# A change to a kernel

A Trainium2 kernel in raw Bass. Each change is traced through the code before it is run; then its result is given, and at the end why.

## The inputs

From the reference program:

~~~python
D_MODEL = 1024
BATCH = 1
SEQ = 256
DEPTH = 2
CHUNK = 64
N_A_LAYERS = DEPTH // 2
N_B_LAYERS = DEPTH - N_A_LAYERS
GMLP_BLOCK = 128
GMLP_WIDTH = D_MODEL
GMLP_GROUPS = 8
GMLP_GROUP_DIM = GMLP_WIDTH // GMLP_GROUPS
N_HEADS = 16
HEAD_DIM = D_MODEL // N_HEADS
LEFT_CHUNKS = 8
BAND = (LEFT_CHUNKS + 1) * CHUNK
PAD = LEFT_CHUNKS * CHUNK
REL_CLIP = 128
REL_SIZE = 2 * REL_CLIP + 1
D_FF = ((8 * D_MODEL // 3 + 127) // 128) * 128
CONV_WIDTH = 3
EPS = 1e-6
NEG_INF = -1e30
PLE_DIM = 256
SB_HEADS = 8
SB_HEAD_DIM = 64
SB_WIDTH = SB_HEADS * SB_HEAD_DIM
RW_HEADS = 8
RW_HEAD_DIM = 64
RW_WIDTH = RW_HEADS * RW_HEAD_DIM
RW_DECAY_LORA = 64
RW_AAA_LORA = 64
RW_GATE_LORA = 160
RW_GN_EPS = 64e-5
RW_IN = 3 * RW_WIDTH + RW_DECAY_LORA + RW_AAA_LORA + RW_GATE_LORA
HYB_IN = 3 * SB_WIDTH + RW_IN
HYB_OUT = SB_WIDTH + RW_WIDTH
MLA_HEADS = 16
MLA_NOPE = 64
MLA_ROPE = 32
MLA_V = 64
MLA_Q_RANK = 384
MLA_KV_RANK = 256
MLA_DOWN = MLA_Q_RANK + MLA_KV_RANK + MLA_ROPE
def setup_inputs(seed=0):
    out = dict(first_inputs(seed))
    for name, value in second_inputs(seed + 1).items():
        if name != "x":
            out[name + "_2"] = value
    return out
def setup_inputs(seed=0):
    import zlib
    import numpy as np
    out = dict(_drawn_inputs(seed))
    spreads = {}
    factors = {'a_v_norm_g': 5.007,
     'a_b_s': 7.592,
     'kv_norm_g': 8.0,
     'b_norm_g': 8.0,
     'f_conv_b': 5.26,
     'ffn_conv_b_2': 8.0,
     'ple_gate_norm_2': 5.866,
     'rw_a0_2': 4.227,
     'rw_k_k_2': 2.999,
     'rw_ln_w_2': 3.168,
     'rw_ln_b_2': 8.0,
     'mla_q_norm_2': 8.0,
     'mla_kv_norm_2': 5.198}
    for name, (base, spread) in spreads.items():
        noise = np.random.default_rng([zlib.crc32(name.encode()), seed]).standard_normal(out[name].shape)
        drawn = base * np.exp(spread * noise) if base else spread * noise
        out[name] = __import__('jax').numpy.asarray(drawn.astype(out[name].dtype))
    for name, factor in factors.items():
        out[name] = (out[name] * factor).astype(out[name].dtype)
    return out
~~~

## The kernel

This version passes the check below. Parts that the changes do not touch are left out, as marked.

~~~python
from contextlib import ExitStack
import numpy as np
import concourse.bass as bass
from concourse import mybir
F32 = mybir.dt.float32
F32R = mybir.dt.float32r
I32 = mybir.dt.int32
ALU = mybir.AluOpType
ACT = mybir.ActivationFunctionType
AX_X = mybir.AxisListType.X
P = 128
T = 256
D = 1024
KD = D // P
FF = 2816
KF = FF // P
PAIRS = KF // 2
CHUNK = 16 * P
RING = 4
AHEAD = 3
EPS = 1e-6
GN_EPS = 64e-5
NEG = -1e30
HCON = 6 * 128 + 6 * 64
HEADS = 16
RBLK = 4
RCH = 64
NRCH = T // RCH
MLA_SCALE = 96 ** -0.5
DECAY = -float(np.exp(np.float64(-0.5)))
_PLAN = [("gm_u", 2), ("gm_v", 4), ("gm_w", 2), ("gm_o", 4), ("up0", 22), ("dn0", 11),
         ("at_k", 4), ("at_q", 4), ("at_v", 4), ("at_o", 4), ("up1", 22), ("dn1", 11),
         ("hy", 14), ("hy_o", 4), ("up2", 22), ("dn2", 11), ("pl_p0", 1), ("pl_g0", 4),
         ("ml_d", 3), ("ml_k", 2), ("ml_v", 1), ("ml_q", 3), ("ml_o", 4),
         ("up3", 22), ("dn3", 11), ("pl_p1", 1), ("pl_g1", 4)]
C0, NCH = {}, 0
for _name, _n in _PLAN:
    C0[_name] = NCH
    NCH += _n
_VECS = [("a_norm", 8), ("a_vnorm", 8), ("kv_norm", 8), ("b_norm", 8), ("f_norm0", 8), ("f_norm1", 8),
         ("cw0", 132), ("cw1", 132), ("cb0", 44), ("cb1", 44), ("fin1", 8),
         ("at_norm0", 8), ("at_norm1", 8), ("ff_norm0", 8), ("ff_norm1", 8),
         ("cw2", 66), ("cw3", 66), ("cb2", 22), ("cb3", 22),
         ("pl_norm0", 8), ("pl_norm1", 8), ("pl_gnorm0", 8), ("pl_gnorm1", 8),
         ("rw_mu", 15), ("rw_a0", 4), ("rw_kk", 4), ("rw_ka", 4), ("rw_rk", 4), ("rw_lnw", 4), ("rw_lnb", 4),
         ("q_norm", 3), ("c_norm", 2), ("fin2", 8),
         ("eps", 1), ("gn_eps", 1), ("freq", 1), ("turn", 1), ("phase", 1), ("ln256", 1)]
VC, NV = {}, 0
# ... lines 49 to 66 stand in the diff
def source(c):
    if c < 2:
        return c + 4
    if c < 6:
        return c - 2
    if C0["at_q"] <= c < C0["at_q"] + 4:
        return c + 4
    if C0["at_v"] <= c < C0["at_v"] + 4:
        return c - 4
    if c in (C0["hy"] + 9, C0["hy"] + 10):
        return 2 * C0["hy"] + 19 - c
    if C0["ml_d"] <= c < C0["ml_d"] + 3:
        return C0["ml_d"] + (c - C0["ml_d"] + 1) % 3
    if C0["ml_k"] <= c < C0["ml_q"]:
        return c + 3
    if C0["ml_q"] <= c < C0["ml_o"]:
        return c - 3
    return c
LOOPED = ((2, C0["at_q"] // RING), ((C0["at_o"] + RING - 1) // RING, (C0["hy"] + 9) // RING),
          ((C0["hy"] + 10) // RING + 1, C0["ml_d"] // RING),
          ((C0["ml_o"] + RING - 1) // RING, NCH // RING), (NCH, NCH))
BY_ACT = (0, 1, 2, 8, 9, 11, 13, 12, 14, 15, 16, 17, 19, 20, 21)
BY_DVE = (3, 4, 5, 6, 7, 8, 10, 14, 16, 18)
EVACS = {4: 2}
MADE_AT = {12: 13, 13: 12, 10: 11, 11: 10}
def build(nc, stream, x_t, vecs, wst, bsp, rel, hyc, w0, lora, mlc, pos, p_t, out):
    with ExitStack() as ctx:
        def sem(name):
            return ctx.enter_context(nc.semaphore(name))
        def sb(name, shape, dt=F32, where=ctx):
            return where.enter_context(nc.sbuf_tensor(name, shape, dt))
        raw = [sb(f"raw{i}", [P, CHUNK]) for i in range(RING)]
        w_hi = [sb(f"w_hi{i}", [P, CHUNK], F32R) for i in range(RING)]
        sb("lo_offset", [P, 32])
        w_lo = [sb(f"w_lo{i}", [P, CHUNK], F32R) for i in range(RING)]
        hT = sb("hT", [P, KD, T])
        vec = sb("vec", [P, NV])
        eye_ones = sb("eye_ones", [P, 2 * P])
        rs = sb("rs", [P, T])
# ... lines 106 to 110 left out
        with ExitStack() as ph:
            xt = sb("xt", [P, KD, T], where=ph)
            xA = sb("xA", [P, KD, 2, T], F32R, ph)
# ... lines 114 to 153 left out
            stats, heads_out = (at_st, ml_st), (xA, xB)
# ... lines 155 to 180 left out
        ps = ctx.enter_context(nc.psum_tensor("ps", [P, 8, 512], F32))
        eye, ones = eye_ones[:, 0:P], eye_ones[:, P:2 * P]
        def half(bank, h):
            return ps[:, bank, T * h:T * h + T]
# ... lines 185 to 201 left out
        chunk_used = sem("chunk_used")
# ... lines 203 to 205 left out
        h_updated = sem("h_updated")
        sq_made = sem("sq_made")
        ss_summed = sem("ss_summed")
        sq_added = sem("sq_added")
        sq_folded = sem("sq_folded")
        rs_made = sem("rs_made")
        gate_half, tail_sq = sem("gate_half"), sem("tail_sq")
# ... lines 213 to 217 left out
        raw_hi = sem("raw_hi")
        raw_lo = sem("raw_lo")
        raw_scaled = sem("raw_scaled")
        dve_own = sem("dve_own")
        act_own = sem("act_own")
# ... lines 223 to 276 left out
        def early_tile(n):
            return xB if n in (N_FF1, N_HY, N_ML) else xA
# ... lines 279 to 289 left out
        class Chunk:
            def __init__(self, first, it=None):
                self.first, self.it, self.slot = first, it, first % RING
            def count(self, more):
                return self.first + more if self.it is None else self.it * RING + (self.first + more)
            def landed(self):
                n = 16 * (self.first // RING + 1)
                return n if self.it is None else self.it * 16 + n
            def ahead(self):
                if self.it is None and self.first + AHEAD >= NCH:
                    return None
                return Chunk(self.first + AHEAD, self.it)
# ... lines 302 to 306 left out
        def wait_up(eng, g):
            if g in ends_chunk:
                eng.wait_ge(chunk_used, ends_chunk[g] + 1)
# ... lines 310 to 312 left out
        def _(sp):
# ... lines 314 to 341 left out
            for b in range(4):
                sp.wait_ge(xt_made, FINAL_XT + b + 1)
# ... lines 344 to 346 left out
        def _(pool):
# ... lines 348 to 361 left out
            pool.wait_ge(h_updated, 8)
# ... lines 363 to 377 left out
            pool.wait_ge(h_updated, 16)
            pool.dma_start(hcon[:], hyc[:, 2 * P:]).then_inc(hy_landed, 16)
            pool.dma_start(w0b, bass.AP(w0.tensor, 0, [[0, P], [1, 512]])).then_inc(hy_landed, 16)
            pool.wait_ge(x_lo_made, 5 * (OUT_HY + 1))
            pool.dma_start(lora_w[:], lora).then_inc(lora_landed, 16)
            add_squares(N_FF2)
            pool.wait_ge(h_updated, 20)
# ... lines 385 to 388 left out
            add_squares(N_PL0)
            add_squares(N_ML)
            add_squares(N_FF3)
            pool.wait_ge(h_updated, 32)
            pool.dma_start(pl_in[:], p_t[1]).then_inc(p_landed, 16)
            add_squares(N_PL1)
            add_squares(N_FIN2)
        @block.scalar
        def _(act):
            own = Own(act, act_own)
            def split_hi(c):
# ... lines 400 to 402 left out
                at_least(act, chunk_used, c.count(1 - RING))
# ... lines 404 to 413 left out
            def square(n, b, preload=True):
                if b == 0 and preload:
                    nc.scalar.preload_act_table_set("natural_log_exp_and_others")
                act.wait_ge(h_updated, 4 * (n - 1) + b + 1)
# ... lines 418 to 425 left out
            def root_norm(n):
                act.wait_ge(ss_summed, n + 1)
                inverse_root(rs[:], half(4, 0), D, rs_made)
# ... lines 429 to 432 left out
            def round_x(o, dst):
                for u in range(len(UNITS)):
                    round_unit(o, dst, u)
# ... lines 436 to 443 left out
            def ffn(f, n):
# ... lines 445 to 460 left out
                def pair(q, par, cu, cg, first=False, second=False):
# ... lines 462 to 467 left out
                    if both:
                        act.wait_ge(chunk_used, cu.count(1))
                        if first:
                            act.wait_ge(raw_scaled, SCALED_AT[n] + 1)
# ... lines 472 to 479 left out
                    act.wait_ge(chunk_used, cg.count(1))
                    if first:
                        act.wait_ge(raw_scaled, SCALED_AT[n] + 2)
# ... lines 483 to 508 left out
            def exponent(a, m):
                act.wait_ge(max_made, KD * a + m + 1)
                pr, st = probs[a][m % 3], stats[a]
                for i in range(2):
                    for t, (lo, hi) in enumerate(((0, P), (P, 384))):
# ... lines 514 to 558 left out
            def gelu(g):
                act.wait_ge(chunk_used, g + 1)
# ... lines 561 to 565 left out
                else:
                    act.wait_ge(raw_scaled, g + 1 if g < 2 else g - 3)
# ... lines 568 to 582 left out
            for u in range(4):
                round_unit(OUT_GATED, xB, u)
            gelu(7)
            round_unit(OUT_GATED, xB, 4)
            split_and_square("gm_o", N_FF0)
            round_x(OUT_FF0, xB)
# ... lines 589 to 593 left out
            round_x(OUT_KV, xB)
            early = EARLY[N_AT][1]
            for g in range(1, early):
                split_hi(Chunk(C0["at_k"] + g).ahead())
            def qkv_copy(g):
                act.wait_ge(chunk_used, C0["at_k"] + g + 1)
# ... lines 600 to 607 left out
            for g in range(5):
                if g >= early:
                    split_hi(Chunk(C0["at_k"] + g).ahead())
                else:
                    act.wait_ge(raw_scaled, SCALED_AT[N_AT] + g + 1)
                qkv_copy(g)
                if g == early - 1:
                    round_x(OUT_Q, xA)
# ... lines 616 to 655 left out
            round_x(OUT_FF1, xA)
# ... lines 657 to 667 left out
            inverse_root(rs[:], rs[:], 1, rs_made)
            split_hi(Chunk(c0 + 1).ahead())
            round_x(OUT_HY, xA)
# ... lines 671 to 690 left out
            def hy_copy(g):
                act.wait_ge(chunk_used, c0 + g + 1)
                if g < EARLY[N_HY][1]:
                    act.wait_ge(raw_scaled, SCALED_AT[N_HY] + g + 1)
# ... lines 695 to 783 left out
                           (20, 7), (21, 1)):
                copy_product(i, dst)
            for b in range(2):
                act.wait_ge(g_proj, b + 1)
                nc.scalar.activation(slot[4][:, 2 * b:2 * b + 2, :],
                                     ps[:, 3, :].rearrange("p (b t) -> p b t", b=2), ACT.Copy).then_inc(g_out, 1)
            act.wait_ge(ch_y, 1)
            for b in range(2):
                nc.scalar.activation(slot[12][:, 2 * b:2 * b + 2, :],
                                     ps[:, 4 + b, :].rearrange("p (b t) -> p b t", b=2), ACT.Copy).then_inc(y_made, 1)
            for b in range(2):
                act.wait_ge(yc_made, b + 1)
                nc.scalar.activation(slot[13][:, 2 * b:2 * b + 2, :], slot[12][:, 2 * b:2 * b + 2, :],
                                     ACT.Square).then_inc(y_sq, 1)
            for b in range(2):
                act.wait_ge(y_var, b + 1)
                own.mark(nc.scalar.activation(slot[14][:, 2 * b:2 * b + 2, :],
                                              ps[:, b, :].rearrange("p (b t) -> p b t", b=2), ACT.Ln,
                                              bias=col("gn_eps")))
                own.wait()
                nc.scalar.activation(slot[14][:, 2 * b:2 * b + 2, :], slot[14][:, 2 * b:2 * b + 2, :], ACT.Exp,
                                     scale=-0.5).then_inc(y_rstd, 1)
            for b in range(2):
                act.wait_ge(ro_made, b + 1)
                nc.scalar.activation(xB[:, 4 + 2 * b:6 + 2 * b, 0, :], slot[15][:, 2 * b:2 * b + 2, :],
                                     ACT.Copy).then_inc(ro_hi, 1)
            co = C0["hy_o"]
            nc.scalar.preload_act_table_set("natural_log_exp_and_others")
            split_hi(Chunk(co + 1).ahead())
            square(N_FF2, 0, preload=False)
            split_hi(Chunk(co + 2).ahead())
            for b in range(1, 4):
                square(N_FF2, b)
            split_hi(Chunk(co + 3).ahead())
            split_hi(Chunk(co + 4).ahead())
            root_norm(N_FF2)
# ... lines 820 to 829 stand in the diff
                    else:
                        act.wait_ge(chunk_used, c0 + 1)
                    nc.scalar.activation(pl_sq[:, 2 * b:2 * b + 2, :], ps[:, b, :].rearrange("p (b t) -> p b t", b=2),
                                         ACT.Square).then_inc(e_evac, 1)
                split_hi(Chunk(c0).ahead())
                act.wait_ge(e_ss, i + 1)
                inverse_root(pl_rb[:], half(5, 1), D, e_rs)
                for g in range(4):
                    c = Chunk(c0 + 1 + g)
                    if g < 3:
# ... lines 840 to 852 stand in the diff
                                         ACT.Sigmoid).then_inc(g_on, 1)
                    if g == 3:
                        nc.scalar.preload_act_table_set("natural_log_exp_and_others")
                    for b in ((), (0,), (1,), (2, 3))[g]:
                        square(n + 1, b, preload=False)
                split_hi(c.ahead())
                root_norm(n + 1)
            ple(0)
            c0 = C0["ml_d"]
            def split_nope_hi(c):
                act.wait_ge(raw_landed[c.slot], c.landed())
                act.wait_ge(chunk_used, c.count(1 - RING))
                nc.scalar.activation(packed(w_hi[c.slot]), nope(raw[c.slot]), ACT.Copy).then_inc(hi_made, 1)
            def latent(s):
                act.wait_ge(raw_scaled, SCALED_AT[N_ML] + s + 1)
                b, n = ((2, 2), (4, 1), (0, 2))[s]
                two = ps[:, s, 0:n * T].rearrange("p (b t) -> p b t", b=n)
                nc.scalar.activation(xt[:, b:b + n, :], two, ACT.Square).then_inc(c_evac, 1)
                for k, h in ((((2, 0),), (), ((0, 0), (1, 1)))[s]):
                    nc.scalar.activation(xA[:, k, 0, :], half(s, h), ACT.Copy, scale=col("q_norm", k)).then_inc(lq_hi, 1)
                if s < 2:
                    nc.scalar.activation(xA[:, 3 + s, 0, :], half(s, 1 - s), ACT.Copy,
                                         scale=col("c_norm", s)).then_inc(kv_hi, 1)
            def latent_roots():
                act.wait_ge(c_ss, 2)
                own.mark(nc.scalar.activation(ml_tok[:, 0:2], ps[:, 4, 0:2], ACT.Ln, bias=col("eps"), scale=1.0 / 384))
                own.mark(nc.scalar.activation(ml_tok[:, 2:4], ps[:, 4, 2:4], ACT.Copy))
                own.wait()
                nc.scalar.activation(ml_tok[:, 0:2], ml_tok[:, 0:2], ACT.Exp, scale=-0.5).then_inc(c_rs, 1)
            def v_copy(i):
                wait_up(act, 8 + i)
                t, n = divmod(i, 2)
                nc.scalar.activation(ml_v[:, t, 512 * n:512 * n + 512], ps[:, V_BANK[i], :], ACT.Copy,
                                     scale=ml_tok[:, 2 + t:3 + t]).then_inc(ml_evac, 1)
            def q_copy(m):
                wait_up(act, 12 + m)
# ... lines 889 to 945 left out
            split_and_square("ml_o", N_FF3)
            round_x(OUT_FF3, xB)
            ffn(3, N_FF3)
            ple(1)
        @block.vector
        def _(dve):
# ... lines 952 to 955 left out
            def split_lo(c):
                if c is None:
                    return
                dve.wait_ge(hi_made, c.count(1))
                nc.vector.tensor_tensor(w_lo[c.slot][:], raw[c.slot][:], w_hi[c.slot][:].bitcast(F32),
                                        ALU.subtract).then_inc(lo_made, 1)
            def root(n):
                dve.wait_ge(rs_made, n + 1)
# ... lines 964 to 995 left out
            def scale_x(o, dst, gain):
                for k in range(KD):
                    nc.vector.scalar_tensor_tensor(out=xt[:, k, :], in0=hT[:, k, :],
                                                   scalar=col(gain, k), in1=rs[:],
                                                   op0=ALU.mult, op1=ALU.mult).then_inc(xt_made, 1)
                    if k in rest_after:
                        rest_x(o, dst, rest_after[k])
                rest_x(o, dst, 4)
# ... lines 1004 to 1011 left out
            def scale_early(n, i, c, bank):
                dve.wait_ge(chunk_used, c + 1)
                two = ps[:, bank, :].rearrange("p (b t) -> p b t", b=2)
                nc.vector.tensor_tensor(two, two, rs[:].unsqueeze(1).broadcast_to([P, 2, T]),
                                        ALU.mult).then_inc(raw_scaled, 1)
            def add_quarter(b, bank):
                nc.vector.tensor_tensor(hT[:, 2 * b:2 * b + 2, :], hT[:, 2 * b:2 * b + 2, :],
                                        ps[:, bank, :].rearrange("p (b t) -> p b t", b=2),
                                        ALU.add).then_inc(h_updated, 1)
            def add_projection(name, n, banks=(4, 5, 6, 7)):
                for g in range(4):
                    split_lo(Chunk(C0[name] + g).ahead())
                    dve.wait_ge(chunk_used, C0[name] + g + 1)
# ... lines 1025 to 1030 left out
            def ffn(f, n):
# ... lines 1032 to 1049 left out
                def product(q, par):
# ... lines 1051 to 1054 left out
                    else:
                        up = ps[:, 2 * par, :].rearrange("p (b t) -> p b t", b=2)
                        if isinstance(q, int) and q == 0:
                            dve.wait_ge(raw_scaled, SCALED_AT[n] + 1)
# ... lines 1059 to 1065 left out
                def pair(q, par, cu, cg, first=False, second=False):
                    product_first = second and f == 2
                    if first:
                        for i in range(2):
                            scale_early(n, i, c0 + i, i)
# ... lines 1071 to 1107 left out
                for b in range(4):
                    if b < 3:
                        dve.wait_ge(down_bank, 3 * f + b + 1)
                    else:
                        dve.wait_ge(chunk_used, d0 + PAIRS)
# ... lines 1113 to 1127 left out
            def biased_max(a, m, bias, sign, by=None):
# ... lines 1129 to 1132 left out
                for i in range(2):
                    for t, (lo, hi) in enumerate(((0, P), (P, 384))):
# ... lines 1135 to 1144 left out
            def normalise(a, m):
# ... lines 1146 to 1148 left out
                for i in range(2):
                    for t, (lo, hi) in enumerate(((0, P), (P, 384))):
# ... lines 1151 to 1179 left out
            root(N_GM)
            for g in range(2):
                scale_early(N_GM, g, g, g)
# ... lines 1183 to 1199 left out
            scale_early(N_GM, 2, 6, 2)
            for k in range(KD):
                if k == 6:
                    scale_early(N_GM, 3, 7, 3)
# ... lines 1204 to 1216 left out
                if k in rest_after:
                    rest_x(OUT_GATED, xB, rest_after[k])
            rest_x(OUT_GATED, xB, 4)
            split_lo(Chunk(7).ahead())
            add_projection("gm_o", N_FF0)
            root(N_FF0)
            scale_x(OUT_FF0, xB, "f_norm0")
            ffn(0, N_FF0)
            root(N_AT)
            refine(rs[:], half(4, 0), D, at_pr[0][:, 0, 0:T])
            scale_x(OUT_KV, xB, "kv_norm")
            early = EARLY[N_AT][1]
            def at_max(m):
                biased_max(0, m, lambda i, t: at_bias[:, 2 * m + i, P * (1 - t):T], -1.0)
            scale_early(N_AT, 0, C0["at_k"], 0)
            scale_early(N_AT, 1, C0["at_k"] + 1, 1)
            split_lo(Chunk(C0["at_k"] + 1).ahead())
            scale_early(N_AT, 2, C0["at_k"] + 2, 2)
            dve.wait_ge(x_lo_made, 5 * OUT_Q)
            scale_x(OUT_Q, xA, "b_norm")
# ... lines 1237 to 1272 left out
            root(N_FF1)
            scale_x(OUT_FF1, xA, "f_norm1")
# ... lines 1275 to 1278 left out
            link(nc.vector.scalar_tensor_tensor(out=rs[:], in0=half(4, 1), scalar=1.0 / D, in1=fin_rs[:], op0=ALU.mult,
                                                op1=ALU.mult))
            nc.vector.tensor_tensor(rs[:], rs[:], fin_rs[:], ALU.mult).then_inc(fin_mean, 1)
            split_lo(Chunk(c0).ahead())
            nc.vector.tensor_scalar(om_mu[:], col("rw_mu", 0, 15), -1.0, 1.0, ALU.mult, ALU.add).then_inc(mu_ready, 1)
            root(N_HY)
            link(nc.vector.tensor_tensor(rs[:], rs[:], fin_rs[:], ALU.mult))
            scale_x(OUT_HY, xA, "at_norm0")
# ... lines 1287 to 1318 left out
            for g in range(3):
                scale_early(N_HY, g, c0 + g, g)
# ... lines 1321 to 1454 left out
            for b in range(2):
                dve.wait_ge(y_mean, b + 1)
                y = slot[12][:, 2 * b:2 * b + 2, :]
                nc.vector.tensor_tensor(y, y, ps[:, b, :].rearrange("p (b t) -> p b t", b=2), ALU.subtract).then_inc(yc_made, 1)
            dve.wait_ge(yc_made, 2)
            for k in range(RBLK):
                own.mark(nc.vector.scalar_tensor_tensor(out=slot[15][:, k, :], in0=slot[12][:, k, :],
                                                        scalar=col("rw_lnw", k), in1=slot[4][:, k, :], op0=ALU.mult,
                                                        op1=ALU.mult))
            dve.wait_ge(bonus_made, 6)
            for b in range(2):
                own.wait()
                dve.wait_ge(y_rstd, b + 1)
                y = slot[15][:, 2 * b:2 * b + 2, :]
                link(nc.vector.tensor_tensor(y, y, slot[14][:, 2 * b:2 * b + 2, :], ALU.mult))
                nc.vector.tensor_tensor(y, y, slot[9][:, 2 * b:2 * b + 2, :], ALU.add).then_inc(ro_made, 1)
            for b in range(2):
                dve.wait_ge(ro_hi, b + 1)
                nc.vector.tensor_tensor(xB[:, 4 + 2 * b:6 + 2 * b, 1, :], slot[15][:, 2 * b:2 * b + 2, :],
                                        xB[:, 4 + 2 * b:6 + 2 * b, 0, :].bitcast(F32), ALU.subtract).then_inc(ro_lo, 1)
            co = C0["hy_o"]
            for g in range(4):
                if g == 1 or g == 2:
                    split_lo(Chunk(co + g).ahead())
                dve.wait_ge(chunk_used, co + g + 1)
                if g == 0:
                    dve.wait_ge(fin_scaled, KD)
                add_quarter(g, 4 + g)
                if g:
                    rest_early(N_FF2, g - 1)
            rest_early(N_FF2, 3)
            fold_squares(N_FF2)
            split_lo(Chunk(co + 3).ahead())
            split_lo(Chunk(co + 4).ahead())
            root(N_FF2)
            scale_x(OUT_FF2, xB, "ff_norm0")
# ... lines 1491 to 1508 stand in the diff
                        own.wait()
                    added = nc.vector.tensor_tensor(pl_sq[:, to:to + 2, :], pl_sq[:, to:to + 2, :],
                                                    pl_sq[:, by:by + 2, :], ALU.add)
                    if by:
                        own.mark(added)
                added.then_inc(e_folded, 1)
                split_lo(Chunk(c0).ahead())
                dve.wait_ge(e_rs, i + 1)
                for k in range(KD):
                    own.mark(nc.vector.scalar_tensor_tensor(out=pl_e[:, k, :], in0=half(k // 2, k % 2),
# ... lines 1519 to 1531 stand in the diff
                                            ALU.add).then_inc(h_updated, 1)
                    if g == 1:
                        split_lo(Chunk(c0 + 3).ahead())
                    if i and g:
                        dve.wait_ge(h_updated, 4 * n + g + 1)
                        for k in (range(4), (4, 5))[g - 1]:
                            gained(k)
                    if n + 1 in EARLY and g:
                        rest_early(n + 1, g - 1)
                if n + 1 in EARLY:
                    rest_early(n + 1, 3)
                    fold_squares(n + 1)
                split_lo(c.ahead())
            ple(0)
            root(N_ML)
            c0 = C0["ml_d"]
            def split_nope_lo(c):
                dve.wait_ge(hi_made, c.count(1))
                nc.vector.tensor_tensor(packed(w_lo[c.slot]), nope(raw[c.slot]), packed(w_hi[c.slot]).bitcast(F32),
                                        ALU.subtract).then_inc(lo_made, 1)
            def rest_query(nth, k, s, h):
                dve.wait_ge(lq_hi, nth)
                nc.vector.scalar_tensor_tensor(out=xA[:, k, 1, :], in0=half(s, h), scalar=col("q_norm", k),
                                               in1=xA[:, k, 0, :].bitcast(F32), op0=ALU.mult,
                                               op1=ALU.subtract).then_inc(lq_lo, 1)
            def query_root():
                dve.wait_ge(c_rs, 2)
                y, tmp = ml_tok[:, 0:2], ml_tok[:, 4:6]
                link(nc.vector.tensor_tensor(tmp, y, y, ALU.mult))
                link(nc.vector.scalar_tensor_tensor(out=tmp, in0=ps[:, 4, 0:2], scalar=EPS * 384, in1=tmp, op0=ALU.add,
                                                    op1=ALU.mult))
                link(nc.vector.tensor_scalar(tmp, tmp, 0.5 / 384, -1.5, ALU.mult, ALU.add))
                link(nc.vector.tensor_tensor(y, y, tmp, ALU.mult))
            def k_scale(m):
                wait_up(dve, m)
                nc.vector.tensor_tensor(ml_k[:, m, :], half(K_BANK[m], 0), ml_rs[1], ALU.mult).then_inc(k_evac, 1)
# ... lines 1568 to 1577 left out
            scale_early(N_ML, 0, c0, 0)
            scale_early(N_ML, 1, c0 + 1, 1)
            for s in range(2):
                dve.wait_ge(kv_hi, s + 1)
                nc.vector.scalar_tensor_tensor(out=xA[:, 3 + s, 1, :], in0=half(s, 1 - s), scalar=col("c_norm", s),
                                               in1=xA[:, 3 + s, 0, :].bitcast(F32), op0=ALU.mult,
# ... lines 1584 to 1588 left out
            scale_early(N_ML, 2, c0 + 2, 2)
# ... lines 1590 to 1637 left out
            add_projection("ml_o", N_FF3, O_BANK)
            root(N_FF3)
            scale_x(OUT_FF3, xB, "ff_norm1")
            ffn(3, N_FF3)
            ple(1)
            own.wait()
            root(N_FIN2)
            for b in range(4):
                nc.vector.tensor_tensor(xt[:, 2 * b:2 * b + 2, :], pl_sq[:, 2 * b:2 * b + 2, :],
                                        rs[:].unsqueeze(1).broadcast_to([P, 2, T]), ALU.mult).then_inc(xt_made, 1)
        @block.tensor
        def _(pe):
# ... lines 1650 to 1679 left out
            def sum_folded(n):
                pe.wait_ge(sq_folded, FOLD_AT[n] + 1)
                plain(half(4, 0), ones, xt[:, 6, :], True, False)
                last = plain(half(4, 0), ones, xt[:, 7, :], False, True)
                if n == N_HY:
                    pe.wait_ge(fin_folded, 1)
                    plain(half(4, 1), ones, slot[2][:, 0, :], False, False)
                    last = plain(half(4, 1), ones, slot[2][:, 1, :], False, True)
                last.then_inc(ss_summed, 1)
            def wide_chunk(c, bank, x, ready=None, between={}, blocks=2):
                if c not in in_halves:
                    pe.wait_ge(lo_made, c.count(1))
                for k in range(KD):
                    if k in between:
                        between[k]()
                    if ready is not None:
                        ready(k, x_hi_made)
                        for part in range(2):
                            for b in range(blocks):
                                plain(half(bank, b), weight(c, 2 * k + b)[part], x[:, k, 0, :],
                                      k == 0 and b == 0 and part == 0, False)
                        ready(k, x_lo_made)
                        for b in range(blocks):
                            last = plain(half(bank, b), weight(c, 2 * k + b)[0], x[:, k, 1, :], False, k == KD - 1)
                        continue
                    for b in range(blocks):
                        last = three(half(bank, b), *weight(c, 2 * k + b), x[:, k, 0, :], x[:, k, 1, :],
                                     k == 0 and b == 0, k == KD - 1)
                last.then_inc(chunk_used, 1)
            def natural_chunk(c, bank, x, ready=None, between={}):
                pe.wait_ge(lo_made, c.count(1))
                for k in range(KD):
                    if k in between:
                        between[k]()
# ... lines 1714 to 1718 left out
                last.then_inc(chunk_used, 1)
            def x_ready(o):
                def ready(k, made):
                    for u, (lo, _) in enumerate(UNITS):
                        if lo == k:
                            pe.wait_ge(made, 5 * o + u + 1)
                return ready
            def early_ready(n):
                def ready(k, made):
                    if k % 2 == 0:
                        pe.wait_ge(raw_hi if made is x_hi_made else raw_lo, 4 * EARLY_AT[n] + k // 2 + 1)
                return ready
            def early_pair(n, ca, cb, at):
                x, ready = early_tile(n), early_ready(n)
                pe.wait_ge(lo_made, cb.count(1))
                for k in range(KD):
                    if k == at:
                        sum_folded(n)
                    ready(k, x_hi_made)
                    for bank, c in enumerate((ca, cb)):
# ... lines 1739 to 1743 left out
                    for bank, c in enumerate((ca, cb)):
                        for b in range(2):
                            last = plain(half(bank, b), weight(c, 2 * k + b)[0], x[:, k, 1, :], False, k == KD - 1)
                        if k == KD - 1:
                            last.then_inc(chunk_used, 1)
            def ffn(f, n, o, x=xB):
                c0, base, both = C0[f"up{f}"], PAIRS * f, f < 2
                up_used = up_conv if both else prod_made
                def pair(q, par, cu, cg, ready=None):
                    if ready is None:
                        pe.wait_ge(up_used, q + (base - 1))
                    wide_chunk(cu, 2 * par, x, ready)
                    if ready is None:
                        pe.wait_ge(gate_conv, q + (base - 1))
                    wide_chunk(cg, 2 * par + 1, x)
                def down(d, c, start=False, stop=False):
                    pe.wait_ge(lo_made, c.count(1))
# ... lines 1761 to 1771 left out
                    last.then_inc(chunk_used, 1)
                early_pair(n, Chunk(c0), Chunk(c0 + 1), 4)
                pair(1, 1, Chunk(c0 + 2), Chunk(c0 + 3), x_ready(o))
# ... lines 1775 to 1785 left out
            def project(name, x, ready):
                for g in range(4):
                    wide_chunk(Chunk(C0[name] + g), 4 + g, x, ready if g == 0 else None)
# ... lines 1789 to 1792 left out
            wide_chunk(in_halves[0], 0, xA, early_ready(N_GM), {4: lambda: pe.wait_ge(lo_made, 1)})
            pe.wait_ge(second_lo, 1)
            wide_chunk(in_halves[1], 1, xA, None, {4: lambda: pe.wait_ge(lo_made, 2)})
            def x_sums():
                pe.wait_ge(eye_landed, 16)
                sum_folded(N_GM)
# ... lines 1799 to 1810 left out
            natural_chunk(Chunk(2), 2, xA, None, {5: x_sums})
            natural_chunk(Chunk(3), 3, xA)
            pe.wait_ge(gm_evac, 1)
            natural_chunk(Chunk(4), 0, xA)
            pe.wait_ge(gm_evac, 2)
            natural_chunk(Chunk(5), 1, xA)
            pe.wait_ge(gm_evac, 3)
            wide_chunk(Chunk(6), 2, xA)
            pe.wait_ge(gm_evac, 4)
            wide_chunk(Chunk(7), 3, xA, None, {2: spatial_mix})
            pe.wait_ge(xt_made, 8 * OUT_GATED + 2)
            project("gm_o", xB, x_ready(OUT_GATED))
            ffn(0, N_FF0, OUT_FF0)
            def scores(m):
# ... lines 1825 to 1828 left out
                for i, r in enumerate(rows2):
                    plain(ps[:, 4 + i, 0:P], at_qT[r, m, 0:P], at_k[r, m, 0:P])
                for i, r in enumerate(rows2):
# ... lines 1832 to 1857 left out
            wide_chunk(Chunk(c0 + 2), 2, early_tile(N_AT))
            wide_chunk(Chunk(c0 + 3), 3, xB, x_ready(OUT_KV))
            pe.wait_ge(qkv_evac, 1)
            wide_chunk(Chunk(c0 + 4), 0, xA, x_ready(OUT_Q))
            pe.wait_ge(qkv_evac, 2)
            wide_chunk(Chunk(c0 + 5), 1, xA, None, {2: lambda: scores(0), 6: lambda: scores(1)})
            pe.wait_ge(qkv_evac, 5)
            wide_chunk(Chunk(c0 + 6), 0, xA, None, {4: lambda: turn(0, 0), 5: lambda: scores(2)})
            pe.wait_ge(qkv_evac, 6)
            wide_chunk(Chunk(c0 + 7), 1, xA, None, {2: lambda: turn(0, 1), 3: lambda: scores(3), 6: lambda: turn(0, 2)})
# ... lines 1868 to 1878 left out
            wide_chunk(Chunk(C0["at_o"]), 4, xA, ready_o, {2: lambda: mixes(6, 7)})
            for g in range(1, 4):
                wide_chunk(Chunk(C0["at_o"] + g), 4 + g, xA)
            ffn(1, N_FF1, OUT_FF1, xA)
# ... lines 1883 to 1935 left out
            for g in range(14):
                if g == 4:
                    pe.wait_ge(rs_made, N_HY + 1)
# ... lines 1939 to 1948 left out
                elif g < EARLY[N_HY][1]:
                    wide_chunk(Chunk(c0 + g), hy_bank(g), early_tile(N_HY))
                elif g >= 12:
                    natural_chunk(Chunk(c0 + g), hy_bank(g), xA, None, stick_in[g])
                else:
                    wide_chunk(Chunk(c0 + g), hy_bank(g), xA, x_ready(OUT_HY) if g == EARLY[N_HY][1] else None,
# ... lines 1955 to 2060 left out
            for c in range(NRCH):
# ... lines 2062 to 2066 left out
                elif c:
                    if c == 2:
                        pe.wait_ge(lo_made, co[3].count(1))
# ... lines 2070 to 2082 left out
                    for p, s, hf in each():
                        plain(ps[s, 2, 64 * p:64 * p + 64], tile(3, hf, p, c), u(p, s), stop=False)
                        last = plain(ps[s, 2, 64 * p:64 * p + 64], tile(5, hf, p, c), tile(6, hf, p, c), start=False)
                    last.then_inc(ch_s, 1)
                for p, s, hf in each():
                    out = ps[s, 4 + p // 2, T * (p % 2) + RCH * c:T * (p % 2) + RCH * c + RCH]
                    if c:
                        plain(out, state((c - 1) % 2, p, s), tile(0, hf, p, c), stop=False)
                    plain(out, u(p, s), tile(13, hf, p, c), start=c == 0, stop=False)
                    last = plain(out, tile(6, hf, p, c), tile(14, hf, p, c), start=False)
            last.then_inc(ch_y, 1)
            out_rows(3, 0)
            out_rows(3, 1)
            head_sums(0, 12, h_mean, y_mean, lambda b: pe.wait_ge(y_made, b // 2 + 1) if b % 2 == 0 else None)
            out_rows(3, 2)
            out_rows(3, 3)
            out_rows(0, 0)
            head_sums(0, 13, h_mean, y_var, lambda b: pe.wait_ge(y_sq, b // 2 + 1) if b % 2 == 0 else None)
            for k in range(1, 4):
                out_rows(0, k)
            for k in range(4):
                out_rows(1, k)
            for g in range(4):
                for k in range(4, KD):
                    if g == 0 and k % 2 == 0:
                        pe.wait_ge(ro_lo, k // 2 - 1)
                    last = out_rows(g, k)
                last.then_inc(chunk_used, 1)
            ffn(2, N_FF2, OUT_FF2)
            def last_gate(n, c):
                pe.wait_ge(lo_made, c.count(1))
                pe.wait_ge(h_updated, 4 * n + 1)
                for b, out in enumerate((half(5, 0), half(1, 0))):
                    for k in range(KD):
                        if b and k == 5:
                            square_sums(n + 1, (0, 2))
# ... lines 2119 to 2131 stand in the diff
                    if b % 2 and b < KD - 1:
                        last.then_inc(e_done, 1)
                last.then_inc(chunk_used, 1)
                def e_sums():
# ... lines 2136 to 2149 stand in the diff
                plain(half(5, 0), ones, xt[:, 3, :], True, False)
                plain(half(5, 0), ones, xt[:, 4, :], False, True).then_inc(c_ss, 1)
            def token_sums():
                pe.wait_ge(k_evac, 1)
                for t in range(2):
                    plain(ps[:, 4, 2 + t:3 + t], ml_rs[1][:, P * t:P * t + P], eye[:, 0:1], t == 0, True)
                for t in range(2):
                    for k in range(3):
                        last = plain(ps[:, 4, t:t + 1], xt[:, k, P * t:P * t + P], ones[:, 0:1], False, k == 2)
                last.then_inc(c_ss, 1)
            c0 = C0["ml_d"]
            early_pair(N_ML, Chunk(c0), Chunk(c0 + 1), 5)
            wide_chunk(Chunk(c0 + 2), 2, early_tile(N_ML), None, {5: latent_sums})
            for m in range(KD):
                c = Chunk(C0["ml_k"] + m // 4)
                if m % 4 == 0:
                    pe.wait_ge(lo_made, c.count(1))
                if m == 0:
                    pe.wait_ge(kv_lo, 2)
                elif m == 1:
                    pe.wait_ge(kr_made, 1)
                elif m == 2:
                    pe.wait_ge(lq_lo, 1)
                    plain(half(6, 0), ml_fold[64:128, :], ml_kr[64:128, :]).then_inc(fold_done, 1)
                elif m == 4:
                    pe.wait_ge(lq_lo, 3)
                elif m >= 5:
                    pe.wait_ge(k_evac, m - 4)
                if m == 5:
                    pe.wait_ge(c_evac, 3)
                    token_sums()
                for k in range(2):
                    last = three(half(K_BANK[m], 0), *weight(c, 4 * k + m % 4), xA[:, 3 + k, 0, :], xA[:, 3 + k, 1, :], k == 0, k == 1)
                last.then_inc(chunk_used if m % 4 == 3 else up_done, 1)
            c = Chunk(C0["ml_v"])
            pe.wait_ge(lo_made, c.count(1))
            for i in range(4):
                t, n = divmod(i, 2)
                pe.wait_ge(k_evac, 4 + i)
                for k in range(2):
                    last = three_natural(ps[:, V_BANK[i], :], xA[:, 3 + k, 0, P * t:P * t + P], xA[:, 3 + k, 1, P * t:P * t + P],
                                         *weight(c, KD * k + 4 * n, 4), k == 0, k == 1)
                last.then_inc(chunk_used if i == 3 else up_done, 1)
            def q_pair(m):
# ... lines 2194 to 2200 left out
                for i in range(6 * m, 6 * m + 6):
                    (h, k), c = divmod(i, 3), Chunk(C0["ml_q"] + i // 16)
                    if i % 16 == 0:
                        pe.wait_ge(lo_made, c.count(1))
                    last = three(half(m % 2, h % 2), *weight(c, i % 16), xA[:, k, 0, :], xA[:, k, 1, :],
                                 k == 0 and h % 2 == 0, k == 2)
                    if i % 16 == 15:
                        last.then_inc(chunk_used, 1)
                if m < 7:
                    last.then_inc(up_done, 1)
            def ml_scores(m):
# ... lines 2212 to 2218 left out
                for (qlo, qhi), (lo, hi), keys in (((0, P), (0, P), P), ((P, T), (P, 384), T)):
                    for i, r in enumerate(rows2):
                        plain(ps[:, 4 + i, lo:hi], ml_q[r, m, qlo:qhi], ml_k[r, m, 0:keys], lo == 0, False)
                    for i, r in enumerate(rows2):
# ... lines 2223 to 2256 left out
            pe.wait_ge(lo_made, Chunk(C0["ml_o"]).count(1))
# ... lines 2258 to 2263 left out
            pe.wait_ge(lo_made, Chunk(C0["ml_o"] + 1).count(1))
# ... lines 2265 to 2277 left out
            for k in (6, 7):
                for g in range(2):
                    last = o_rows(g, (k,))
                    if k == 7:
                        last.then_inc(chunk_used, 1)
            for g in range(2, 4):
                wide_chunk(Chunk(C0["ml_o"] + g), O_BANK[g], xB)
            ffn(3, N_FF3, OUT_FF3)
# ... lines 2286 to 2308 left out
    after = (i[:, None] > i[None, :])
# ... lines 2310 to 2323 left out
def kernel(**inputs):
# ... lines 2325 to 2360 left out
    vecs = {
# ... lines 2362 to 2364 left out
        "at_norm0": a["attn_norm_2"][0], "at_norm1": a["attn_norm_2"][1], "ff_norm0": a["ffn_norm_2"][0],
        "ff_norm1": a["ffn_norm_2"][1], "cw2": a["ffn_conv_w_2"][0], "cw3": a["ffn_conv_w_2"][1],
        "cb2": a["ffn_conv_b_2"][0], "cb3": a["ffn_conv_b_2"][1], "pl_norm0": a["ple_norm_2"][0],
        "pl_norm1": a["ple_norm_2"][1], "pl_gnorm0": a["ple_gate_norm_2"][0], "pl_gnorm1": a["ple_gate_norm_2"][1],
# ... lines 2369 to 2401 left out
~~~

## The check

Each version is built for the chip and then run in the instruction-level simulator with its race detector on. The run must end, and the outputs must be finite and agree with the reference within bounds. A version can fail by a data race, a semaphore race, a deadlock, NaN or inf, wrong values, a read of memory that it has not written, or a refusal by the build. The simulator fills memory that was never written with NaN and refuses most reads of bytes that still belong to an earlier tile.

## Change 1, to the kernel above

~~~diff
--- before.py
+++ after.py
@@ -49,18 +49,19 @@
 for _name, _n in _VECS:
     VC[_name] = NV
     NV += _n
-OUT_GATED, OUT_FF0, OUT_KV, OUT_Q, OUT_FF1, OUT_HY, OUT_FF2, OUT_PL0, OUT_FF3, OUT_PL1 = range(10)
+OUT_GATED, OUT_FF0, OUT_KV, OUT_Q, OUT_FF1, OUT_HY, OUT_FF2, OUT_FF3 = range(8)
 N_GM, N_FF0, N_AT, N_FF1, N_HY, N_FF2, N_PL0, N_ML, N_FF3, N_PL1, N_FIN2 = range(11)
 EARLY = {N_GM: ("a_norm", 4), N_FF0: ("f_norm0", 2), N_AT: ("kv_norm", 3), N_FF1: ("f_norm1", 2), N_HY: ("at_norm0", 3),
-         N_FF2: ("ff_norm0", 2), N_ML: ("at_norm1", 3), N_FF3: ("ff_norm1", 2)}
+         N_FF2: ("ff_norm0", 2), N_PL0: ("pl_gnorm0", 4), N_ML: ("at_norm1", 3), N_FF3: ("ff_norm1", 2),
+         N_PL1: ("pl_gnorm1", 5)}
 EARLY_AT = {n: i for i, n in enumerate(EARLY)}
 SCALED_AT = {n: sum(c for m, (_, c) in EARLY.items() if m < n) for n in EARLY}
 FOLDED = tuple(range(N_FIN2))
 POOLED = {n: 2 if n in FOLDED else 1 for n in range(11)}
 ADDED_BY = {n: sum(POOLED[m] for m in range(n)) for n in range(11)}
 FOLD_AT = {n: i for i, n in enumerate(FOLDED)}
-FINAL_XT = 8 * 10
-GATE_BANK = (4, 6, 7, 5)
+FINAL_XT = 8 * 8
+GATE_BANK = (6, 7, 4, 5)
 K_BANK, V_BANK, O_BANK = (3, 7, 0, 1, 2, 3, 7, 0), (1, 2, 3, 7), (0, 1, 6, 7)
 UNITS = ((0, 1), (1, 2), (2, 4), (4, 6), (6, 8))
 BESIDE = 8
@@ -820,10 +821,9 @@
             round_x(OUT_FF2, xB)
             ffn(2, N_FF2)
             def ple(i):
-                n, o = (N_PL0, OUT_PL0) if i == 0 else (N_PL1, OUT_PL1)
+                n = N_PL1 if i else N_PL0
                 c0 = C0[f"pl_p{i}"]
                 square_norm(n)
-                round_x(o, xA)
                 for b in range(4):
                     if b < 3:
                         act.wait_ge(e_done, 3 * i + b + 1)
@@ -840,13 +840,13 @@
                         split_hi(c.ahead())
                     elif i:
                         square(n + 1, 2, preload=False)
-                        act.wait_ge(gate_half, 1)
+                        act.wait_ge(raw_scaled, SCALED_AT[n] + 4)
                         nc.scalar.activation(pl_sg[1][:, 0, :], half(5, 0), ACT.Sigmoid).then_inc(g_on, 1)
-                        act.wait_ge(chunk_used, c.count(1))
+                        act.wait_ge(raw_scaled, SCALED_AT[n] + 5)
                         nc.scalar.activation(pl_sg[1][:, 1, :], half(1, 0), ACT.Sigmoid).then_inc(g_on, 1)
                         nc.scalar.preload_act_table_set("natural_log_exp_and_others")
                         break
-                    act.wait_ge(chunk_used, c.count(1))
+                    act.wait_ge(raw_scaled, SCALED_AT[n] + g + 1)
                     if g >= 2:
                         act.wait_ge(h_updated, 4 * n + g - 1)
                     nc.scalar.activation(pl_sg[g % 2][:], ps[:, GATE_BANK[g], :].rearrange("p (b t) -> p b t", b=2),
@@ -1491,18 +1491,21 @@
             ffn(2, N_FF2)
             def gained(k):
                 own.mark(nc.vector.tensor_scalar(pl_sq[:, k, :], hT[:, k, :], col("fin2", k), None, ALU.mult))
-            def gate_tail(n):
-                for b in range(2):
+            def gate_tail(n, c):
+                for b, out in enumerate((half(5, 0), half(1, 0))):
+                    if b:
+                        dve.wait_ge(chunk_used, c.count(1))
+                    else:
+                        dve.wait_ge(gate_half, 1)
+                    nc.vector.tensor_tensor(out, out, rs[:], ALU.mult).then_inc(raw_scaled, 1)
                     dve.wait_ge(g_on, 8 + b)
                     link(nc.vector.tensor_tensor(pl_sg[1][:, b, :], pl_sg[1][:, b, :], pl_e[:, 6 + b, :], ALU.mult))
                     link(nc.vector.tensor_tensor(hT[:, 6 + b, :], hT[:, 6 + b, :], pl_sg[1][:, b, :], ALU.add))
                     nc.vector.tensor_tensor(xt[:, 6 + b, :], hT[:, 6 + b, :], hT[:, 6 + b, :], ALU.mult).then_inc(tail_sq, 1)
                     gained(6 + b)
             def ple(i):
-                n, o = (N_PL0, OUT_PL0) if i == 0 else (N_PL1, OUT_PL1)
+                n = N_PL1 if i else N_PL0
                 c0 = C0[f"pl_p{i}"]
-                root(n)
-                scale_x(o, xA, f"pl_gnorm{i}")
                 for evacs, to, by in ((2, 0, 2), (4, 4, 6), (4, 4, 0)):
                     dve.wait_ge(e_evac, 4 * i + evacs)
                     if by == 0:
@@ -1519,13 +1522,15 @@
                                                             scalar=col(f"pl_norm{i}", k), in1=pl_rb[:], op0=ALU.mult,
                                                             op1=ALU.mult))
                 own.wait()
+                root(n)
                 for g in range(4):
                     c = Chunk(c0 + 1 + g)
                     if g < 2:
                         split_lo(c.ahead())
                     if i and g == 3:
-                        gate_tail(n)
+                        gate_tail(n, c)
                         break
+                    scale_early(n, g, c0 + 1 + g, GATE_BANK[g])
                     dve.wait_ge(g_on, 4 * i + g + 1)
                     link(nc.vector.tensor_tensor(pl_sg[g % 2][:], pl_sg[g % 2][:], pl_e[:, 2 * g:2 * g + 2, :], ALU.mult))
                     nc.vector.tensor_tensor(hT[:, 2 * g:2 * g + 2, :], hT[:, 2 * g:2 * g + 2, :], pl_sg[g % 2][:],
@@ -2119,13 +2124,11 @@
                         last = three(out, *weight(c, 2 * k + b), xA[:, k, 0, :], xA[:, k, 1, :], k == 0, k == KD - 1)
                     last.then_inc(chunk_used if b else gate_half, 1)
             def ple(i):
-                n, o = (N_PL0, OUT_PL0) if i == 0 else (N_PL1, OUT_PL1)
+                n = N_PL1 if i else N_PL0
                 c = Chunk(C0[f"pl_p{i}"])
                 pe.wait_ge(p_lo, i + 1)
                 pe.wait_ge(lo_made, c.count(1))
                 for b in range(KD):
-                    if b == 4:
-                        sum_folded(n)
                     for k in range(2):
                         last = three(half(b // 2, b % 2), *weight(c, KD * k + b), pl_x[:, k, 0, :], pl_x[:, k, 1, :],
                                      k == 0, k == 1)
@@ -2136,14 +2139,17 @@
                     pe.wait_ge(e_folded, i + 1)
                     plain(half(5, 1), ones, pl_sq[:, 4, :], True, False)
                     plain(half(5, 1), ones, pl_sq[:, 5, :], False, True).then_inc(e_ss, 1)
+                pe.wait_ge(h_updated, 4 * n)
                 for g in range(4):
+                    if g == 2:
+                        pe.wait_ge(rs_made, n + 1)
                     if g == 3:
                         pe.wait_ge(e_rs, i + 1)
                         if i:
                             last_gate(n, Chunk(C0["pl_g1"] + 3))
                             break
-                    early = {3: e_sums} if g == 1 else {}
-                    wide_chunk(Chunk(C0[f"pl_g{i}"] + g), GATE_BANK[g], xA, x_ready(o) if g == 0 else None, early)
+                    between = ({3: lambda: sum_folded(n)}, {3: e_sums}, {}, {})[g]
+                    wide_chunk(Chunk(C0[f"pl_g{i}"] + g), GATE_BANK[g], xA, early_ready(n) if g == 0 else None, between)
             ple(0)
             def latent_sums():
                 pe.wait_ge(c_evac, 2)
~~~

### Trace

1. The diff, hunk by hunk:
   - Constants: the OUT_ list drops OUT_PL0 and OUT_PL1, FINAL_XT goes from 80 to 64, EARLY gains N_PL0 (4) and N_PL1 (5), and GATE_BANK goes from (4,6,7,5) to (6,7,4,5).
   - ACT `ple`: `round_x(o, xA)` goes, and sigmoids wait on `raw_scaled` instead of `chunk_used` or `gate_half`.
   - DVE `gate_tail`: scales half(5,0) and half(1,0) by `rs`.
   - DVE `ple`: `root`/`scale_x` go, `root(n)` moves after `pl_e`, and `scale_early` is added per gate.
   - PE `ple`: `sum_folded(n)` moves from the projection into gate 0 at k=3, a wait for `h_updated` 4n and one for `rs_made` n+1 before g=2 are added, and gate 0 uses `early_ready`.

2. Are the OUT counts consistent? Remaining `scale_x` calls are GATED's loop, FF0, KV, Q, FF1, HY, FF2 and FF3: eight outputs. `round_x` covers the same eight, at 5 units each. OUT_FF3=7 therefore waits x_hi_made 36..40. `FINAL_XT = 8 * 8` equals eight outputs times 8 `xt_made`, and the final four make 65..68. The counts agree.

3. `raw_scaled` counts: the EARLY values in order are 4,2,3,2,3,2,4,3,2,5, so SCALED_AT[N_PL0]=16, [N_ML]=20, [N_FF3]=23, [N_PL1]=25. In ple(0), `scale_early` runs for g=0..3, giving 17..20; ACT waits `SCALED_AT[n] + g + 1`, 17..20. In ple(1), g=0,1,2 give 26..28 and `gate_tail` gives 29 and 30; ACT waits +4=29 and +5=30. `latent` in ML waits 21 upward. The dict order follows n, so EARLY_AT gives N_PL0=6, N_ML=7, N_FF3=8, N_PL1=9 at four `raw_hi`/`raw_lo` each. All match if the square and rest code is keyed on EARLY; those lines are left out.

4. Who fills xA for gate 0? `early_tile` returns xA for N_PL0 and N_PL1. The fillers are `square(n,b)` on ACT and `rest_early` on DVE at the end of `ffn`; their bodies are left out. The xA readers before are `early_pair` of N_FF2 and N_FF3; the later FFN chunks use `x=xB`. The `h_updated` behind N_PL's square waits for `down_bank`/`chunk_used` of the down chunks, later on PE. During ple(0) the next early tile is xB (N_ML), whose last readers are ffn 2's up chunks. No overlap with gate reads of xA.

5. Could moving `sum_folded` deadlock? ACT `square_norm(n)` now waits for `ss_summed` n+1 before any `e_evac`. PE reaches it after the projection (p_lo, lo_made of c0) and the first three k of gate 0. Gate 0 needs lo_made of c0+1. Chunk dn's look-ahead runs to c0-1+3=c0+2, so c0+1 and c0+2 belong to the FFN's look-ahead, before ple; `split_hi(Chunk(c0).ahead())` in ple is c0+3. Gate 0 needs no `e_evac`, since it writes bank 6 and the projection banks 0..3. It needs h_updated 4n=24 or 36, reached by the FFN's fourth quarter. DVE waits first for e_evac, with nothing PE needs behind it except e_folded (gate 1, k=3), and lo of c0+3 (gate 2), placed after the folds. ACT gives e_evac right after the root. The chain advances.

6. Banks 6 and 7 for gates 0 and 1: were they drained? They held down projections; `pe.wait_ge(h_updated, 4 * n)` closes this, and also covers half(4,0) for `sum_folded`. The old form of that protection went with `x_ready` and the move of `sum_folded`, and is now replaced.

7. Gate 2 in bank 4: half(4,0) holds the sum that ACT reads in `root_norm(n)`. `if g == 2: pe.wait_ge(rs_made, n + 1)` orders the write after that read. Gate 3 in bank 5 still waits for `e_rs`, after ACT read half(5,1).

8. ple(1) tail: `last_gate` writes half(5,0), then half(1,0), and at b=1, k=5 calls `square_sums(n + 1, (0, 2))`. `root_norm` reads half(4,0), so the sums presumably go there. Bank 4 now holds gate 2, formerly gate 0, and the printed wait is only `h_updated` 4n+1=37. Is gate 2 read out by then? On ACT, the g=2 pass waits raw_scaled 28 (DVE's scaling of bank 4 done), runs the sigmoid on bank 4, and only then `square(n+1, 1)`. The Trainium skill's PSUM page calls ScalarE a strict FIFO queue. The list (0, 2) omits quarter 1, and POOLED[N_FIN2]=1, which fits one Pool add of quarter 1 into quarter 0. A wait on that add lies behind square 1, hence behind both reads of bank 4. The waits inside `square_sums` are left out; the printed structure supports order but does not show it.

9. Tail on DVE: `gate_half` 1 precedes scaling half(5,0); `chunk_used` precedes half(1,0). PE is then in bank 1 while DVE and ACT use bank 5, different banks. half(1,0) is scaled after PE finished. g_on: ple(0) gives 4, ple(1) 5,6,7, then 8 and 9; `gate_tail` waits 8+b after its own raw_scaled increment, so no cycle arises. ACT's `square(n+1,2)` needs h_updated 39, which DVE makes before `gate_tail`. Between DVE and ACT on one bank: the sigmoid waits for raw_scaled and DVE next multiplies only pl_sg.

10. `rs` lifetime: now read through the gates. `root_norm(n+1)` on ACT overwrites it after the sigmoids that waited for raw_scaled 20 or 30, so every reader is done. `root(n)` precedes the first read. `refine` is not involved.

11. Removed `round_x`/`scale_x` also delayed ACT's write of `pl_sq`. Its new predecessor is ss_summed, from sq_folded, issued by DVE at the end of its FFN work. So DVE's earlier accesses to shared space are behind it. xt: the fold's tiles 6 and 7 are read by PE before ss_summed, and ACT overwrites xt only with square(n+1), after root_norm(n).

12. Legality and value: DVE reads one PSUM tensor plus SBUF `rs` and writes fp32 PSUM, the form other `scale_early` calls use. (gain*h)W times rs equals the old product, since rs varies by token, the column index. `pl_gnorm0/1` exist in `_VECS`.

13. Weighing: counts, waits and lifetimes close. The riskiest access is the square sum into bank 4 beside gate 2; ACT's order of sigmoid before `square(n+1, 1)` should close it, with the left-out `square_sums` and FFN tails as the remaining risk. The forecast is a pass.

Verdict before the run: it passes the check (chance of passing: 76 in 100).

### Result

The version passed the check. It also gave the right result on a Trainium2 chip.

## Why change 1 passed

A near version failed with a data race:

~~~text
PsumBankConflict: PSUM bank conflict (core 0): Activation READ(ps) and the earlier PE WRITE(ps) both use PSUM bank 4, partitions 0-31, and nothing orders them: the earlier instruction is PE instruction #8205 and engine Activation is only synchronized with PE instructions through #8186.
Prior Instruction I-11792 :  PE Matmult wait:S[raw_hi]>=28 out=[dt.float32@ps_set+2048:[[4096, 128], [1, 256]]] in=[dt.float32r@xA_set+3072:[[4096, 128], [1, 256]], dt.float32r@w_hi2_set+1536:[[2048, 128], [1, 128]]] start_tensor_calc=False stop_tensor_calc=False tile_size=(128, 128) tile_position=(0, 0) 
[cut]
~~~

From that version to this one:

~~~diff
--- before.py
+++ after.py
@@ -62,5 +62,5 @@
 FOLD_AT = {n: i for i, n in enumerate(FOLDED)}
 FINAL_XT = 8 * 8
-GATE_BANK = (4, 6, 7, 5)
+GATE_BANK = (6, 7, 4, 5)
 K_BANK, V_BANK, O_BANK = (3, 7, 0, 1, 2, 3, 7, 0), (1, 2, 3, 7), (0, 1, 6, 7)
 UNITS = ((0, 1), (1, 2), (2, 4), (4, 6), (6, 8))
@@ -2140,5 +2140,8 @@
                     plain(half(5, 1), ones, pl_sq[:, 4, :], True, False)
                     plain(half(5, 1), ones, pl_sq[:, 5, :], False, True).then_inc(e_ss, 1)
+                pe.wait_ge(h_updated, 4 * n)
                 for g in range(4):
+                    if g == 2:
+                        pe.wait_ge(rs_made, n + 1)
                     if g == 3:
                         pe.wait_ge(e_rs, i + 1)
~~~

The risk is bank 4. Change 1 moves `sum_folded(n)` from the projection into gate 0 at k=3, and `root_norm` on ACT reads that sum from `half(4, 0)`. In the near version `GATE_BANK = (4, 6, 7, 5)` put gate 0 in the same bank.

The PE instruction in the message writes at ps offset 2048, which is bank 4 at 512 fp32 per bank. It waits for raw_hi 28 = 4*6 + 6//2 + 1 and reads xA at 3072 = 6*512. It is therefore gate 0 of `ple(0)` at k=6, after the sum. ACT is ordered with PE only through #8186, before #8205. The message does not name the ACT code line, but the count fits `root_norm(N_PL0)`. From the last sum matmul, which increments `ss_summed`, to the first matmul of k=6 there are three k of six matmuls and one more. That makes 19, as from #8186 to #8205. In that version the sum also started in the very half that gate 0 was accumulating.

The passing version puts gate 0 in bank 6 and gate 2 in bank 4, and `pe.wait_ge(rs_made, n + 1)` holds gate 2 until the read is over. `pe.wait_ge(h_updated, 4 * n)`, 24 or 36, holds gate 0 until DVE has added all four quarters. `early_ready` at k=0 needs only the first raw_hi and the first raw_lo of four. Dropping either wait alone was not run. The PSUM page and the message give the rule: two engines may not use one bank and quadrant unordered.

The trace in hindsight. Steps 6 and 7 decided it: they name the two added waits and the read of half(4,0), which is the real risk.

Step 2 is loose: "`round_x` covers the same eight" is false. It covers seven; OUT_GATED goes through `round_unit`. Likewise `scale_x` has seven calls, and GATED is a separate loop. The total of eight outputs, FINAL_XT=64 and x_hi_made 36 to 40 recount correctly.

Step 5 says that PE needs nothing behind DVE's e_evac wait except e_folded and the lo of c0+3. That list is incomplete: the lo of c0+4, which gate 3 needs, is also behind it, made by `split_lo(c.ahead())` at g=0. DVE makes it before its first `scale_early`, so no cycle arises there.

Step 6 took the down banks, step 8 the waits in `square_sums`, and steps 3, 4 and 11 the square, rest and FFN bodies from left-out lines. The pass settles for the checker that no race or deadlock lies there. The chip run gave the right result too, without showing which left-out wait orders the tail's bank 4.

To carry over. When a norm's sum is moved among the matmuls it used to precede, check which bank the sum and its reader use, and that any later matmul sent to that bank is ordered after the reader's read, and that the banks written earlier than before have been drained.
